# A change to a kernel

A Trainium2 kernel in Tile. Each change is traced through the code before it is run; then its result is given, and at the end why.

## The inputs

From the reference program:

~~~python
D_MODEL = 1024
BATCH = 1
SEQ = 512
DEPTH = 1
GRID_W = 64
CTX_LEN = 256
N_ADA = 6
DIFF_HEADS = 8
DIFF_DH = 64
Q_W = 2 * DIFF_HEADS * DIFF_DH
K_W = 2 * DIFF_HEADS * DIFF_DH
V_W = DIFF_HEADS * 2 * DIFF_DH
ATTN_OUT = V_W
Q_BLK = 128
ROPE_BASE = 10000.0
SGU_CHUNK = 128
SGU_GROUPS = 8
SGU_W = 1024
SGU_GROUP_W = SGU_W // SGU_GROUPS
Z_W = 2 * SGU_W
GATE_W = 2 * D_MODEL
IN_W = Q_W + K_W + V_W + Z_W + GATE_W
PEER_HEADS = 8
PEER_N_KEYS = 128
PEER_N_EXPERTS = PEER_N_KEYS * PEER_N_KEYS
PEER_TOPK = 16
PEER_PK_DIM = 128
PEER_Q_DIM = 2 * PEER_PK_DIM
PEER_BLK = 128
RMS_EPS = 1e-6
kernel_name = 'hybrid_diffattn_sgu_peer_dit_layer'
_drawn_inputs = setup_inputs
def setup_inputs(seed: int = 0) -> dict:
    key = jax.random.key(seed)
    ks = jax.random.split(key, 28)
    D = D_MODEL
    def nrm(k, shape, scale):
        return jax.random.normal(k, shape, jnp.float32) * scale
    return {
        'x': nrm(ks[0], (BATCH, SEQ, D), 1.0),
        'c': nrm(ks[1], (BATCH, D), 1.0),
        'ctx': nrm(ks[2], (BATCH, CTX_LEN, D), 1.0),
        'c_ctx': nrm(ks[3], (D,), 1.0),
        'w_ada': nrm(ks[4], (DEPTH, D, N_ADA * D), 0.2 * D ** -0.5),
        'b_ada': nrm(ks[5], (DEPTH, N_ADA * D), 0.02),
        'g_pre_mix': 1.0 + nrm(ks[6], (DEPTH, D), 0.02),
        'g_post_mix': 1.0 + nrm(ks[7], (DEPTH, D), 0.02),
        'g_pre_ffn': 1.0 + nrm(ks[8], (DEPTH, D), 0.02),
        'g_post_ffn': 1.0 + nrm(ks[9], (DEPTH, D), 0.02),
        'w_in': nrm(ks[10], (DEPTH, D, IN_W), D ** -0.5),
        'b_gate': nrm(ks[11], (DEPTH, GATE_W), 0.02),
        'lambda_q1': nrm(ks[12], (DEPTH, DIFF_DH), 0.1),
        'lambda_k1': nrm(ks[13], (DEPTH, DIFF_DH), 0.1),
        'lambda_q2': nrm(ks[14], (DEPTH, DIFF_DH), 0.1),
        'lambda_k2': nrm(ks[15], (DEPTH, DIFF_DH), 0.1),
        'subln_g': 1.0 + nrm(ks[16], (DEPTH, 2 * DIFF_DH), 0.02),
        'sgu_ln_g': 1.0 + nrm(ks[17], (DEPTH, SGU_W), 0.02),
        'sgu_ln_b': nrm(ks[18], (DEPTH, SGU_W), 0.02),
        'sgu_w': nrm(ks[19], (DEPTH, SGU_GROUPS, SGU_CHUNK, SGU_CHUNK), SGU_CHUNK ** -0.5),
        'sgu_b': 1.0 + nrm(ks[20], (DEPTH, SGU_GROUPS, SGU_CHUNK), 0.02),
        'w_branch_attn': nrm(ks[21], (DEPTH, ATTN_OUT, D), ATTN_OUT ** -0.5),
        'w_branch_sgu': nrm(ks[22], (DEPTH, SGU_W, D), SGU_W ** -0.5),
        'w_out': nrm(ks[23], (DEPTH, D, D), D ** -0.5),
        'peer_w_query': nrm(ks[24], (DEPTH, D, PEER_HEADS * PEER_Q_DIM), D ** -0.5),
        'peer_sub_keys': nrm(ks[25], (DEPTH, 2, PEER_N_KEYS, PEER_PK_DIM), PEER_PK_DIM ** -0.5),
        'peer_u': nrm(ks[26], (DEPTH, PEER_N_EXPERTS, D), D ** -0.5),
        'peer_v': nrm(ks[27], (DEPTH, PEER_N_EXPERTS, D), D ** -0.5),
    }
def setup_inputs(seed=0):
    import zlib
    import numpy as np
    out = dict(_drawn_inputs(seed))
    spreads = {}
    factors = {'g_pre_mix': 6.108,
     'g_post_mix': 7.556,
     'g_pre_ffn': 2.878,
     'g_post_ffn': 8.0,
     'b_gate': 8.0,
     'lambda_q1': 4.827,
     'lambda_k1': 2.951,
     'lambda_q2': 8.0,
     'lambda_k2': 4.675,
     'subln_g': 8.0,
     'sgu_ln_g': 8.0,
     'sgu_ln_b': 8.0,
     'sgu_b': 8.0}
    for name, (base, spread) in spreads.items():
        noise = np.random.default_rng([zlib.crc32(name.encode()), seed]).standard_normal(out[name].shape)
        drawn = base * np.exp(spread * noise) if base else spread * noise
        out[name] = __import__('jax').numpy.asarray(drawn.astype(out[name].dtype))
    for name, factor in factors.items():
        out[name] = (out[name] * factor).astype(out[name].dtype)
    return out
~~~

## The kernel

This version passes the check below. Parts that the changes do not touch are left out, as marked.

~~~python
import math
from collections import deque
from contextlib import ExitStack
import numpy as np
import concourse.bacc as bacc
import concourse.bass as bass
import concourse.tile as tile
from concourse import mybir
from concourse.bass_utils import run_bass_kernel_spmd
from concourse.masks import make_identity
F32 = mybir.dt.float32
F32R = mybir.dt.float32r
# ... lines 13 to 18 left out
PSUM = bass.MemoryType.PSUM
DRAM = bass.MemoryType.DRAM
P = 128
D = 1024
T = 512
NX = 256
NC_ = 8
NT = 4
GRID_W = 64
TOPK = 16
NH = 8
EPS = 1e-6
LAM_INIT = 0.8 - 0.6 * math.exp(0.0)
NEG = -3.0e38
C_GPM, C_GPOM, C_GPF, C_GPOF, C_ADA, C_GATE, C_SUB = 0, 8, 16, 24, 32, 80, 96
N_COLS = 97
R_C, R_CC, R_LNG, R_LNB, R_SB, R_LAM = 0, 1024, 2048, 3072, 4096, 5120
N_ROWS = 5376
IDX_V, IDX_K, IDX_Q, IDX_ZU, IDX_ZV = 0, 8, 16, 24, 32
IDX_GS, IDX_BS, IDX_GA, IDX_BA, IDX_OUT, IDX_QRY = 40, 48, 56, 64, 72, 80
# ... lines 39 to 41 left out
TB = NB * P
# ... lines 43 to 46 left out
def body(ctx, nc, tc, a, out):
    cp = ctx.enter_context(tc.tile_pool(name="cp", bufs=1))
    sm = ctx.enter_context(tc.tile_pool(name="sm", bufs=4))
    dp = ctx.enter_context(tc.tile_pool(name="dp", bufs=1, space=DRAM))
    wp = ctx.enter_context(tc.tile_pool(name="wp", bufs=3))
    fs = ctx.enter_context(ExitStack())
    fp = fs.enter_context(tc.tile_pool(name="fp", bufs=1))
    hs = ExitStack()
    hp_ = hs.enter_context(tc.tile_pool(name="hp", bufs=1))
    ident = cp.tile([P, P], F32, name="ident")
    make_identity(nc, ident)
    ones = cp.tile([P, P], F32, name="ones")
    nc.vector.memset(ones, 1.0)
    mhalf = cp.tile([P, 1], F32, name="mhalf")
    nc.vector.memset(mhalf, -0.5)
    cols = cp.tile([P, N_COLS], F32, name="cols")
    nc.sync.dma_start(cols, a["cols"])
    xnew_d = dp.tile([NT, P, D], F32, name="xnew_d")
    gS_d = dp.tile([SPILL, P, TB], F32, name="gS_d")
    G_d = dp.tile([NBLK // GCH, P, TB, GCH], F32, name="G_d")
    def rsqrt(o, x, scale, eps):
        n = o.shape[-1]
        nc.vector.tensor_scalar(o, x, scale, eps, op0=ALU.mult, op1=ALU.add)
        nc.gpsimd.tensor_tensor(o, o, mhalf.to_broadcast([P, n]), op=ALU.pow)
    def bcast_row(dst, off, n):
# ... lines 72 to 90 stand in the diff
            yield "w", IDX_GS + n
        for n in range(4):
            yield "w", IDX_GA + n
        for n in range(8):
            yield "a", 16 + 2 * n
            yield "w", IDX_BS + n
            yield "a", 17 + 2 * n
        for n in range(4, 8):
            yield "w", IDX_GA + n
        for i, n in enumerate(LAST):
            yield "a", 32 + 2 * i
            yield "w", IDX_BA + n
            yield "a", 33 + 2 * i
        for i in range(8):
            yield "w", IDX_OUT + i
        us = iter(range(n_ahead))
        for k, kind in enumerate(("q", "w")):
            for _ in range(U_START[k]):
                yield "u", next(us)
            for i in range(16):
                yield kind, IDX_QRY + i
                if i % 4 in U_QRY[k]:
                    yield "u", next(us)
        for b in us:
            yield "u", b
        for b in range(NBLK):
            if b >= SPILL and b + AHEAD < NBLK:
                yield "u", b + AHEAD
            yield "v", b
# ... lines 120 to 126 stand in the diff
    RAWS, SPLITS = 4, 3
    state = {"load": 0, "split": 0}
    def w_load(i):
        kind, n = order[i]
        src = {"w": lambda: a["w"][n], "w2": lambda: a["w"][n], "q": lambda: a["w"][n], "a": lambda: a["wada"][n], "u": lambda: a["uT"][n],
               "v": lambda: a["uv"][n * P:(n + 1) * P, D:]}[kind]()
        r = wp.tile([P, D], F32, name="w_raw", tag="w_raw", bufs=RAWS)
        nc.sync.dma_start(r, src)
        raws[i] = r
    def w_split(i):
        r = raws.pop(i)
        if order[i][0] == "a":
            ready[i] = r
            return
        if order[i] in dest:
# ... lines 142 to 145 left out
        nc.scalar.activation(hi, r, AF.Copy)
        ready[i] = (hi, lo)
        lows.append((i, lo, r, hi))
        if not hold[0]:
            w_low()
    def w_low(upto=None):
        while lows and (upto is None or lows[0][0] <= upto):
            i, lo, r, hi = lows.popleft()
            eng = nc.gpsimd if order[i] in on_pool else nc.vector
            eng.tensor_tensor(lo, r, hi.bitcast(F32), op=ALU.subtract)
    def w_ahead(loads, splits):
        while state["load"] < min(loads, len(order)):
            w_load(state["load"])
            state["load"] += 1
        while state["split"] < min(splits, len(order)):
            w_split(state["split"])
            state["split"] += 1
    def w_get(kind, n, splits=SPLITS):
        i = place[kind, n]
        w_ahead(i + RAWS, i + splits)
        w_low(i)
        return ready.pop(i)
    def mm3(ps, lh, ll, rh, rl, first, last):
        nc.tensor.matmul(ps, lh, rh, start=first, stop=False)
        nc.tensor.matmul(ps, lh, rl, start=False, stop=False)
        nc.tensor.matmul(ps, ll, rh, start=False, stop=last)
    hT = [hp_.tile([P, NC_, T], F32R, name=f"hT{k}") for k in range(2)]
    vnat = fp.tile([P, 6, D], F32, name="vnat", tag="big_a")
    zu_d = dp.tile([8, P, T], F32, name="zu_d")
    gs_d = dp.tile([5, P, T], F32, name="gs_d")
    ga_d = dp.tile([4, P, T], F32, name="ga_d")
    rc_d = dp.tile([1, NX], F32, name="rc_d")
    rows_d = dp.tile([4, D], F32, name="rows_d")
    mod = cp.tile([P, 2, 48], F32, name="mod")
    sil = [fp.tile([P, D], F32, name="sil0")]
    att = ExitStack()
    ap_ = att.enter_context(tc.tile_pool(name="attn1", bufs=1))
    hcT = [ap_.tile([P, NC_, NX], F32R, name=f"hcT{k}") for k in range(2)]
    ET = mybir.EngineType
    by_hand = {ET.Pool, ET.DVE, ET.Activation, ET.PE}
# ... lines 186 to 225 stand in the diff
                nc.scalar.activation(cn[i], cn[i], AF.Square, accum_out=rc[:, i:i + 1])
# ... lines 227 to 255 stand in the diff
                            q = slice(i * P, i * P + P)
                            p = pv[half * tiles + i]
                            mm3(p, src[0][:, c, q], src[1][:, c, q], wh[:, r], wl[:, r], c == 0, c == NC_ - 1)
                            if c == NC_ - 1:
                                d = vnat[:, row0 + i, r]
                                if i % 2:
                                    nc.scalar.activation(d, p, AF.Copy)
# ... lines 263 to 308 stand in the diff
            tc.tile_pool(name="psp", bufs=2, space=PSUM) as psp, tc.tile_pool(name="psb", bufs=1, space=PSUM) as psb:
        lamr = a1.tile([P, 256], F32, name="lamr")
        bcast_row(lamr, R_LAM, 256)
        ld = a1.tile([P, 64], F32, name="ld")
        le = a1.tile([P, 2], F32, name="le")
        for k in range(2):
            nc.vector.scalar_tensor_tensor(ld, lamr[:, k * 128:k * 128 + 64], 1.0, lamr[:, k * 128 + 64:k * 128 + 128],
                                           op0=ALU.mult, op1=ALU.mult, accum_out=le[:, k:k + 1])
        nc.scalar.activation(le, le, AF.Exp)
        nlam = a1.tile([P, 1], F32, name="nlam")
        nc.vector.tensor_tensor(nlam, le[:, 1:2], le[:, 0:1], op=ALU.subtract)
        nc.vector.tensor_scalar_add(nlam, nlam, -LAM_INIT)
        ropeC = a1.tile([P, T], F32, name="ropeC")
        nc.sync.dma_start(ropeC, a["rope"][0])
        ropeS = a1.tile([P, T], F32, name="ropeS")
# ... lines 324 to 330 left out
        own = (slice(0, 64), slice(64, 128))
        def hi_lo(hi, lo, src, eng=nc.vector):
            nc.scalar.activation(hi, src, AF.Copy)
            eng.tensor_tensor(lo, src, hi.bitcast(F32), op=ALU.subtract)
        def proj(j):
            ks[j] = a2.tile([P, 2, 2, T + NX], F32R, name="ks")
            for part in (2, 0, 1):
                if part != 1:
                    wh, wl = w_get("w", (IDX_K, None, IDX_Q)[part] + j)
                src, n = (hcT, NX) if part == 1 else (hT, T)
                ps = psp.tile([P, 512], F32, name="ps_proj")
                for c in range(NC_):
                    w = slice(c * P, c * P + P)
                    mm3(ps[:, :n], wh[:, w], wl[:, w], src[0][:, c], src[1][:, c], c == 0, c == NC_ - 1)
                    if c < NC_ - 1:
                        yield n / T
                later.append(lambda j=j, part=part, ps=ps: parts(j, part, ps))
                if part == 1:
                    yield n / T
                    continue
                raw = a2.tile([P, T], F32, name="rp_raw")
                nc.scalar.activation(raw, ps, AF.Copy)
                sw = a2.tile([P, T], F32, name="rp_sw", bufs=1)
                nc.vector.stream_shuffle(sw, raw, [(k + 16) % 32 for k in range(32)])
                (ENG_QR if part else ENG_KR).tensor_tensor(raw, raw, ropeC, op=ALU.mult)
                nc.vector.tensor_tensor(sw, sw, ropeS, op=ALU.mult)
                nc.vector.tensor_tensor(raw, raw, sw, op=ALU.add)
                raws_[j, part] = raw
                yield n / T
        def parts(j, part, ps):
            if part == 1:
                for h in range(2):
                    o, x = own[h], own[1 - h]
                    hi_lo(ks[j][o, 0, h, T:], ks[j][o, 1, h, T:], ps[o, :NX])
                    nc.sync.dma_start(ks[j][x, :, h].bitcast(F32), ks[j][o, :, h].bitcast(F32))
                return
            raw = raws_.pop((j, part))
            if part == 0:
                for h in range(2):
                    hi_lo(ks[j][own[h], 0, h, :T], ks[j][own[h], 1, h, :T], raw[own[h]], ENG_KL)
                return
            qs[j] = a2.tile([P, 2, T], F32R, name="qs")
            ql = a2.tile([P, T], F32R, name="ql", bufs=1)
            for h in range(2):
                o, x = own[h], own[1 - h]
                hi_lo(qs[j][o, h], ql[o], raw[o], ENG_QL)
                nc.sync.dma_start(qs[j][x, h].bitcast(F32), ql[o].bitcast(F32))
        def plain(w, dst):
            wh, wl = w_get("w", w)
            ps = psp.tile([P, 512], F32, name="ps_proj")
            for c in range(NC_):
                w = slice(c * P, c * P + P)
                mm3(ps, wh[:, w], wl[:, w], hT[0][:, c], hT[1][:, c], c == 0, c == NC_ - 1)
# ... lines 384 to 390 stand in the diff
            for h in range(2):
                for n in range(3):
                    k = slice(n * 256, n * 256 + 256)
                    for m in range(2):
                        nc.tensor.matmul(ps[:, h, k], qs[j][:, h, q], ks[j][:, m, h, k], start=m == 0, stop=m == 1)
            mx = sm.tile([P, 2], F32, name="mx")
            nc.vector.reduce_max(mx, ps, axis=AX.X)
            nc.vector.tensor_scalar_mul(mx, mx, -0.125)
            E = a2.tile([P, 2, T + NX], F32, name="E")
            z = sm.tile([P, 2], F32, name="z", bufs=10)
            for h in range(2):
                nc.scalar.activation(E[:, h], ps[:, h], AF.Exp, bias=mx[:, h:h + 1], scale=0.125,
                                     accum_out=z[:, h:h + 1])
            rz = sm.tile([P, 2], F32, name="rz", bufs=10)
            nc.vector.reciprocal(rz, z)
            w = sm.tile([P, 1], F32, name="wz")
            nc.vector.scalar_tensor_tensor(w, z[:, 0:1], nlam, rz[:, 1:2], op0=ALU.mult, op1=ALU.mult)
            nc.vector.scalar_tensor_tensor(E[:, 0], E[:, 1], w, E[:, 0], op0=ALU.mult, op1=ALU.add)
            return E, rz
        st = {}
        def av_t(j, t, E, rz):
# ... lines 412 to 415 left out
            nc.scalar.activation(aT[:, 0:3], pt[:, 0:3], AF.Copy)
            nc.vector.tensor_copy(aT[:, 3:6], pt[:, 3:6])
            return j, t, aT, rz
        def av(j, t, aT, rz):
# ... lines 420 to 424 left out
            for k in range(6):
                nc.tensor.matmul(po[:, t], aT[:, k], vnat[:, k, j * P:j * P + P], start=k == 0, stop=k == 5)
            nc.vector.tensor_copy(st["rz"][:, t:t + 1], rz[:, 0:1])
            junk = a2.tile([P, P], F32, name="o_j")
            nc.scalar.activation(junk, po[:, t], AF.Square, scale=rz[:, 0:1], accum_out=st["ss"][:, t:t + 1])
            if t == NT - 1:
                r = sm.tile([P, NT], F32, name="o_r", bufs=2)
                rsqrt(r, st["ss"], 1.0 / P, EPS)
                nc.vector.tensor_tensor(r, r, st["rz"], op=ALU.mult)
                for u in range(NT):
                    nc.vector.tensor_scalar_mul(onat[:, u, j * P:j * P + P], po[:, u], r[:, u:u + 1])
        for _ in proj(0):
            pass
        for f in later:
# ... lines 439 to 445 stand in the diff
            for t in range(NT):
                cur = (j, t) + scores(j, t)
                for f in later:
# ... lines 449 to 455 stand in the diff
                    if u is None:
                        break
# ... lines 458 to 464 stand in the diff
                prev = cur
        plain(*plains.pop(0))
        prev = av_t(*prev)
        plain(*plains.pop(0))
        av(*prev)
    mg = [fp.tile([P, NC_, T], F32R, name="mg0", tag="big_a"), None]
    with tc.tile_pool(name="sg1", bufs=1) as s1, tc.tile_pool(name="sg2", bufs=2) as s2:
        vln = s1.tile([P, NT, D], F32, name="vln", tag="x16")
        lng = s1.tile([P, D], F32, name="lng")
        lnb = s1.tile([P, D], F32, name="lnb")
        sgb = s1.tile([P, 8, P], F32, name="sgb")
        wsT = s1.tile([P, 8, P], F32, name="wsT")
        big = [s1.tile([P, NC_, T], F32R, name=f"sT{k}", tag=f"big{k}") for k in range(2)]
        with tc.tile_pool(name="pz", bufs=1, space=PSUM) as pzp, tc.tile_pool(name="pu", bufs=2, space=PSUM) as pu:
            us = {}
            def z_u(g):
                us[g] = s2.tile([P, T], F32, name="u_g", bufs=3)
                nc.sync.dma_start(us[g], zu_d[g])
# ... lines 483 to 486 left out
            for half in range(2):
                pz = [pzp.tile([P, 512], F32, name=f"pz{t}") for t in range(NT)]
                for c2 in range(4):
                    wh, wl = w_get("w", IDX_ZV + half * 4 + c2)
                    if half == 0 and c2 == 2:
                        bcast_row(lng, R_LNG, D)
                        bcast_row(lnb, R_LNB, D)
                        bcast_row(sgb.rearrange("p a b -> p (a b)"), R_SB, D)
                        nc.sync.dma_start(wsT, a["wsT"])
                    for cc in range(2):
                        c = c2 * 2 + cc
                        r = slice(cc * 512, cc * 512 + 512)
                        for t in range(NT):
                            q = slice(t * P, t * P + P)
                            mm3(pz[t], hT[0][:, c, q], hT[1][:, c, q], wh[:, r], wl[:, r], c == 0, c == NC_ - 1)
# ... lines 502 to 504 left out
                for t in range(NT):
                    nc.scalar.activation(vln[:, t, half * 512:half * 512 + 512], pz[t], AF.Gelu,
                                         accum_out=zs[:, t, half:half + 1])
            for t in range(NT):
                v = vln[:, t]
                s = sm.tile([P, 1], F32, name="ln_s")
                nc.vector.tensor_tensor(s, zs[:, t, 0:1], zs[:, t, 1:2], op=ALU.add)
                nc.vector.tensor_scalar_mul(s, s, -1.0 / D)
                junk = s2.tile([P, D], BF16, name="ln_j", bufs=1)
                ss = sm.tile([P, 1], F32, name="ln_ss")
                nc.scalar.activation(junk, v, AF.Square, bias=s, accum_out=ss)
                rsqrt(ss, ss, 1.0 / D, 1e-5)
                nc.vector.tensor_scalar(v, v, s, ss, op0=ALU.add, op1=ALU.mult)
                (nc.gpsimd if t < LN_POOL else nc.vector).tensor_tensor(v, v, lng, op=ALU.mult)
                nc.vector.tensor_tensor(v, v, lnb, op=ALU.add)
            gates = {}
            def product(w, src, name):
                wh, wl = w_get("w", w)
                pg = pu.tile([P, T], F32, name=name)
                for c in range(NC_):
                    w = slice(c * P, c * P + P)
                    mm3(pg, wh[:, w], wl[:, w], src[0][:, c], src[1][:, c], c == 0, c == NC_ - 1)
                return pg
            def gate_logits(k, n, away=None):
                pg = product((IDX_GS, IDX_GA)[k] + n, hT, "ps_g")
                g = gates[k, n] = s2.tile([P, T], F32, name="gate", bufs=6)
                nc.scalar.activation(g, pg, AF.Copy)
                if away is not None:
                    nc.sync.dma_start(away, gates.pop((k, n)))
            def gate(k, n, away):
# ... lines 535 to 538 left out
                nc.scalar.activation(gates[k, n], gates[k, n], AF.Sigmoid, bias=cols[:, b:b + 1])
                return gates.pop((k, n))
            def mix(g):
                u = us.pop(g)
# ... lines 543 to 546 left out
                nc.vector.tensor_tensor(m, pm, sgb[:, g:g + 1].to_broadcast([P, NT, P]), op=ALU.add)
                mf = m.rearrange("p a b -> p (a b)")
                nc.vector.tensor_tensor(mf, mf, u, op=ALU.mult)
                nc.scalar.activation(big[0][:, g], mf, AF.Copy)
                nc.vector.tensor_tensor(big[1][:, g], mf, big[0][:, g].bitcast(F32), op=ALU.subtract)
# ... lines 552 to 560 left out
            def ada_late(i):
                w = w_get("a", i)
                junk = s2.tile([P, D], BF16, name="ln_j", bufs=1)
                nc.vector.scalar_tensor_tensor(junk, w, 1.0, sil[0], op0=ALU.mult, op1=ALU.mult,
                                               accum_out=mod[:, 0, i:i + 1])
            for n in range(8):
                ada_late(16 + 2 * n)
                g = gate(0, n, gs_d)
                py = product(IDX_BS + n, big, "ps_m")
                nc.vector.tensor_tensor(msgu[:, n], py, g, op=ALU.mult)
# ... lines 571 to 573 left out
            nc.vector.tensor_scalar_mul(subg, cols[:, C_SUB:C_SUB + 1], 1.0 - LAM_INIT)
            for j in range(NH):
# ... lines 576 to 578 left out
                nc.scalar.activation(oT[0][:, j], po, AF.Copy, scale=subg)
                nc.vector.scalar_tensor_tensor(oT[1][:, j], po, subg, oT[0][:, j].bitcast(F32),
                                               op0=ALU.mult, op1=ALU.subtract)
# ... lines 582 to 584 left out
            for i, n in enumerate(LAST):
# ... lines 586 to 589 left out
                nc.vector.tensor_tensor(g, py, g, op=ALU.mult)
                nc.vector.tensor_tensor(g, g, msgu[:, n], op=ALU.add)
                nc.scalar.activation(mg[0][:, n], g, AF.Copy)
                nc.vector.tensor_tensor(mg[1][:, n], g, mg[0][:, n].bitcast(F32), op=ALU.subtract)
            m = mod[:, 0]
            nc.vector.tensor_tensor(m[:, 16:], m[:, 16:], cols[:, C_ADA + 16:C_ADA + 48], op=ALU.add)
            nc.vector.tensor_tensor(m[:, 16:24], m[:, 16:24], cols[:, C_GPOM:C_GPOM + 8], op=ALU.mult)
            nc.vector.scalar_tensor_tensor(m[:, 32:40], m[:, 32:40], 1.0, cols[:, C_GPF:C_GPF + 8],
                                           op0=ALU.add, op1=ALU.mult)
            nc.vector.tensor_tensor(m[:, 40:48], m[:, 40:48], cols[:, C_GPOF:C_GPOF + 8], op=ALU.mult)
# ... lines 600 to 602 left out
            nc.scalar.activation(mrow, pm, AF.Copy)
            nc.sync.dma_start(rows_d.rearrange("k (c p) -> (k c) p", p=P), mrow)
    hs.close()
    late = ctx.enter_context(tc.tile_pool(name="late", bufs=1, side="right"))
# ... lines 607 to 610 left out
    psu = ctx.enter_context(tc.tile_pool(name="psu", bufs=2, space=PSUM))
    ctx.enter_context(tc.manual_schedule(engines=by_hand))
    with tc.tile_pool(name="o1", bufs=1) as o1, tc.tile_pool(name="o2", bufs=2) as o2:
# ... lines 614 to 621 left out
        with tc.tile_pool(name="py", bufs=1, space=PSUM) as pyp:
            y, xt, yn, ss = {}, {}, {}, {}
            wo = []
            def product_y(c, tiles):
                wh, wl = wo[c]
                for t in tiles:
                    q = slice(t * P, t * P + P)
                    for half in range(2):
                        r = slice(half * 512, half * 512 + 512)
                        mm3(y[t][:, r], mg[0][:, c, q], mg[1][:, c, q], wh[:, r], wl[:, r], c == 0, c == NC_ - 1)
            def norm_y(t):
# ... lines 633 to 636 left out
                nc.scalar.activation(yn[t], y[t], AF.Square, accum_out=r1)
                rsqrt(r1, r1, 1.0 / D, EPS)
                nc.vector.scalar_tensor_tensor(yn[t], y.pop(t), r1, rowt["gg1"], op0=ALU.mult, op1=ALU.mult)
            def x_new(t):
                nc.vector.tensor_tensor(xt[t], xt[t], yn[t], op=ALU.add)
                nc.sync.dma_start(xnew_d[t], xt[t])
                ss[t] = sm.tile([P, 1], F32, name="ss2")
                nc.scalar.activation(yn[t], xt[t], AF.Square, accum_out=ss[t])
                rsqrt(ss[t], ss[t], 1.0 / D, EPS)
            def norm_h2(t):
                nc.vector.scalar_tensor_tensor(yn[t], xt[t], ss[t], rowt["gsc2"], op0=ALU.mult, op1=ALU.mult)
                nc.vector.tensor_tensor(yn[t], yn[t], rowt["sh2"], op=ALU.add)
            def turn_h2(t):
# ... lines 650 to 652 left out
                q = slice(t * P, t * P + P)
                nc.scalar.activation(h2B[0][:, :, q], pt, AF.Copy)
                nc.vector.tensor_tensor(h2B[1][:, :, q], pt, h2B[0][:, :, q].bitcast(F32), op=ALU.subtract)
            for t in range(2):
                y[t] = pyp.tile([P, D], F32, name=f"py{t}")
            for c in range(NC_):
                wo.append(w_get("w", IDX_OUT + c, 2 if c == NC_ - 1 else SPLITS))
# ... lines 660 to 673 left out
            w_ahead(place["u", 1] + RAWS, place["u", 1] + 2)
# ... lines 675 to 680 left out
    ring = ctx.enter_context(tc.tile_pool(name="ring", bufs=AHEAD + 2))
    ge = ctx.enter_context(tc.tile_pool(name="ge", bufs=1))
    acc = [ge.tile([P, D], F32, name=f"acc{t}") for t in range(NA)]
    def u_pass(b, w=None):
        wh, wl = w or w_get("u", b)
        ps = psu.tile([P, TB], F32, name="ps_u")
        for c in range(NC_):
            w = slice(c * P, c * P + P)
            mm3(ps, wh[:, w], wl[:, w], h2B[0][:, c], h2B[1][:, c], c == 0, c == NC_ - 1)
        g = ring.tile([P, TB], F32, name="gS")
        nc.scalar.activation(g, ps, AF.Gelu)
# ... lines 692 to 715 left out
    def dot(t, k, g):
        act = sm.tile([P, 1], F32, name="act")
        junk = ge.tile([P, D], BF16, name="dj")
        nc.vector.scalar_tensor_tensor(junk, g[:, :D], 1.0, h2A[t - NB], op0=ALU.mult, op1=ALU.mult, accum_out=act)
        return t, k, g, act
    def accumulate(t, k, g, act):
        nc.scalar.activation(act, act, AF.Gelu)
        nc.vector.tensor_tensor(act, act, gate[:, t, k:k + 1], op=ALU.mult)
        if k == 0:
            nc.vector.tensor_scalar_mul(acc[t - NB], g[:, D:], act)
        else:
            nc.vector.scalar_tensor_tensor(acc[t - NB], g[:, D:], act, acc[t - NB], op0=ALU.mult, op1=ALU.add)
    def gather_end(left=0):
        while len(pend) > left:
            accumulate(*pend.pop(0))
    def gather_step():
        gather_end(1)
        if len(coming) == LEAD or (coming and not steps):
            pend.append(dot(*coming.pop(0)))
        if steps:
            coming.append(fetch(*steps.pop(0)))
    def gather_to(share):
        while steps and n_steps - len(steps) < n_steps * share:
            gather_step()
    gS = {}
    with tc.tile_pool(name="k1", bufs=1, side="right") as k1:
# ... lines 742 to 752 left out
        def top16(v, ix, src, n):
            rp = k1.tile([P, P], F32, name="rp", bufs=2)
            nc.vector.max(v[:, 0:8], src)
            nc.vector.match_replace(rp[:, :n], v[:, 0:8], src, NEG)
            nc.vector.max(v[:, 8:16], rp[:, :n])
            nc.vector.max_index(ix[:, 0:8], v[:, 0:8], src)
            nc.vector.max_index(ix[:, 8:16], v[:, 8:16], rp[:, :n])
        def sides(n, t):
            s = S.pop((n, t))
            for i in range(4):
                top16(val[t][:, n * 4 + i], idx[t][:, n * 4 + i], s[:, i], P)
                yield 1.1
        def merge(t, pool, ef):
            v = val[t].rearrange("p (h s) k -> p h s k", s=2)
            nc.vector.tensor_tensor(val[t], val[t], rq[t].unsqueeze(2).to_broadcast([P, 16, TOPK]), op=ALU.mult)
            cand = k1.tile([P, NH, 112], F32, name="cand")
            for lo, n0, n1, o in ((0, 4, 16, 0), (4, 12, 4, 64)):
                nc.vector.tensor_tensor(
                    cand[:, :, o:o + n0 * n1].rearrange("p h (i j) -> p h i j", j=n1),
                    v[:, :, 0, lo:lo + n0].unsqueeze(3).to_broadcast([P, NH, n0, n1]),
                    v[:, :, 1, 0:n1].unsqueeze(2).to_broadcast([P, NH, n0, n1]), op=ALU.add)
            yield 1.5
            best = k1.tile([P, NH, TOPK], F32, name="best")
            pos = k1.tile([P, NH, TOPK], U32, name="pos")
            for h in range(NH):
                top16(best[:, h], pos[:, h], cand[:, h], 112)
                yield 1.0
            g = gate[:, t].rearrange("p (h k) -> p h k", h=NH)
            nc.vector.tensor_tensor(g, best, best[:, :, 0:1].to_broadcast([P, NH, TOPK]), op=ALU.subtract)
            ij = k1.tile([P, 2, NH, TOPK], F32, name="ij")
            t0 = k1.tile([P, NH, TOPK], U32, name="t0")
            t1 = k1.tile([P, NH, TOPK], F32, name="t1")
# ... lines 785 to 788 left out
            nc.vector.scalar_tensor_tensor(ij[:, 0], ij[:, 1], -12.0, t1, op0=ALU.add, op1=ALU.max)
            yield 1.1
            nc.vector.tensor_scalar(t1, ij[:, 0], 4.0, 48.0, op0=ALU.mult, op1=ALU.add)
            nc.vector.scalar_tensor_tensor(t1, ij[:, 0], 16.0, t1, op0=ALU.mult, op1=ALU.min)
            nc.vector.tensor_copy(ij[:, 1], pos)
            nc.vector.tensor_tensor(ij[:, 1], ij[:, 1], t1, op=ALU.subtract)
            idxf = k1.tile([P, 16, TOPK], F32, name="idxf")
            nc.vector.tensor_copy(idxf, idx[t])
            yield 1.1
            nc.scalar.activation(g, g, AF.Exp)
            for p in range(2):
                for hh in range(0, NH, 4):
# ... lines 801 to 805 left out
                    nc.vector.tensor_tensor(eq, eq, iv.unsqueeze(2).to_broadcast([P, 4, TOPK, TOPK]), op=ALU.mult)
                    nc.vector.reduce_sum(ef[:, p, hh:hh + 4], eq, axis=AX.X)
                    yield 3.4
                if p == 0:
                    z = sm.tile([P, NH], F32, name="gz")
                    nc.vector.reduce_sum(z, g, axis=AX.X)
                    nc.vector.reciprocal(z, z)
                    nc.vector.tensor_tensor(g, g, z.unsqueeze(2).to_broadcast([P, NH, TOPK]), op=ALU.mult)
                    yield 0.6
            if t >= NB:
                e = k1.tile([P, NH, TOPK], F32, name="e")
                nc.vector.scalar_tensor_tensor(e, ef[:, 0], 128.0, ef[:, 1], op0=ALU.mult, op1=ALU.add)
                nc.vector.tensor_copy(eidx[:, t - NB].rearrange("p (h k) -> p h k", h=NH), e)
            yield 0.3
# ... lines 820 to 826 left out
        def rest(t):
            efs[t] = k1.tile([P, 2, NH, TOPK], F32, name="ef", bufs=2)
            yield from merge(t, k1, efs[t])
            done.add(t)
        def advance(us):
            while us > 0 and any(todo):
                q = todo[0] or todo[1]
                d = next(q[0], None)
# ... lines 835 to 839 left out
        with tc.tile_pool(name="pq", bufs=1, space=PSUM) as pq, \
                tc.tile_pool(name="kq", bufs=2, side="right") as k2:
# ... lines 842 to 844 left out
            for t in range(NA):
                for half in range(2):
# ... lines 847 to 850 left out
                    sl = slice(half * 4, half * 4 + 4)
                    nc.scalar.activation(hA[t][0][:, sl], pT, AF.Copy)
                    nc.vector.tensor_tensor(hA[t][1][:, sl], pT, hA[t][0][:, sl].bitcast(F32), op=ALU.subtract)
            def h2T(k, c, t):
                return h2B[k][:, c, t * P:t * P + P] if t < NB else hA[t - NB][k][:, c]
            def scores_of(n, qn, tiles):
                ready_q = None
                for t in tiles + [None]:
                    if ready_q is not None:
# ... lines 860 to 864 left out
                        nc.scalar.activation(S[n, u], psc, AF.Copy)
                        todo[0].append(sides(n, u))
                        if n == 3:
                            todo[1].append(rest(u))
                    if t is not None:
# ... lines 870 to 873 left out
                        nc.scalar.activation(qT, pT, AF.Copy)
                        ready_q = t, qT
                        for i in range(4):
                            junk = k2.tile([P, P], F32, name=f"qj{i % 2}", bufs=1)
                            ss = rq[t][:, n * 4 + i:n * 4 + i + 1]
                            nc.scalar.activation(junk, qn[t][:, i], AF.Square, accum_out=ss)
                        if n == 3:
                            nc.gpsimd.tensor_scalar(rq[t], rq[t], 1.0 / P, EPS, op0=ALU.mult, op1=ALU.add)
                            nc.gpsimd.tensor_tensor(rq[t], rq[t], mhalf.to_broadcast([P, 16]), op=ALU.pow)
                    yield
            behind = iter(())
            for k, (kind, tiles) in enumerate((("q", [NB, 0]), ("w", [1, 2]))):
                for n in range(4):
                    ps = {t: pq.tile([P, 512], F32, name=f"ps_q{i}{n % 2}") for i, t in enumerate(tiles)}
                    for c2 in range(4):
                        wh, wl = w_get(kind, IDX_QRY + n * 4 + c2)
                        for cc in range(2):
                            c = c2 * 2 + cc
                            r = slice(cc * 512, cc * 512 + 512)
                            for t in tiles:
                                mm3(ps[t], h2T(0, c, t), h2T(1, c, t), wh[:, r], wl[:, r], c == 0, c == NC_ - 1)
                        next(behind, None)
# ... lines 896 to 899 left out
                    for t in tiles:
                        qn[t] = k2.tile([P, 4, P], F32, name="qn", bufs=4)
                        nc.scalar.activation(qn[t], ps[t].rearrange("p (a b) -> p a b", b=P), AF.Copy)
# ... lines 903 to 906 left out
        with tc.tile_pool(name="pg", bufs=3, space=PSUM) as pgp, tc.tile_pool(name="k2", bufs=2, side="right") as k2:
            stg = {}
            pks, oas, obs = {}, {}, {}
            def picks_of(t):
                while t not in pks:
                    while t not in done:
                        advance(1.0)
                    ef = efs.pop(t)
# ... lines 915 to 919 left out
                    nc.scalar.activation(pks[t], pt, AF.Copy)
                return pks[t]
            def one_hots_a(t, o):
                pk = picks_of(t)
                oa = oas[t, o] = k2.tile([P, 8, P], F32, name="oh_a", bufs=3)
                for i in range(8):
                    k = o * 8 + i
                    nc.scalar.activation(oa[:, i], iota, AF.Square, scale=-1.0, bias=pk[:, 1, k:k + 1])
                nc.scalar.activation(oa, oa, AF.Relu, scale=-1.0, bias=ones[:, 0:1])
            def one_hots_b(t, o):
# ... lines 930 to 932 left out
                for i in range(8):
                    nc.vector.tensor_scalar(ob[:, i], iota, pk[:, 0, t0 + i:t0 + i + 1], pk[:, 2, t0 + i:t0 + i + 1],
                                            op0=ALU.is_equal, op1=ALU.mult)
            def gate_matrix(t, o):
                oa, ob = oas.pop((t, o)), obs.pop((t, o))
                if o % 2 == 0:
                    stg[0] = k2.tile([P, NBLK // GCH, 16, GCH], F32, name="stg")
                for q in range(2):
# ... lines 941 to 944 left out
                    nc.scalar.activation(stg[0][:, :, tt:tt + 4].rearrange("p c t g -> p t c g"),
                                         pG.rearrange("p t (c g) -> p t c g", g=GCH), AF.Copy)
# ... lines 947 to 951 left out
            while 0 not in done:
# ... lines 953 to 976 left out
    with tc.tile_pool(name="e1", bufs=2, side="right") as e1, \
            tc.tile_pool(name="po", bufs=1, space=PSUM) as pop:
        gg2 = e1.tile([P, D], F32, name="gg2", bufs=1)
        def finish(t, src, xn):
            ss = sm.tile([P, 2], F32, name="ss3")
            junk = e1.tile([P, D], BF16, name="dj2", bufs=1)
# ... lines 983 to 1013 left out
        def v_pass(b, wh, wl, ah, al, ts, halves=range(2)):
# ... lines 1015 to 1021 left out
        hold[0] = True
# ... lines 1023 to 1073 left out
def rope_tables():
# ... lines 1075 to 1077 left out
    rows, cols = (t // GRID_W).astype(f), (t % GRID_W).astype(f)
# ... lines 1079 to 1086 left out
def kernel(x, c, ctx, c_ctx, w_ada, b_ada, g_pre_mix, g_post_mix, g_pre_ffn, g_post_ffn,
# ... lines 1088 to 1090 left out
    A = np.asarray
    x, ctx = A(x)[0], A(ctx)[0]
# ... lines 1093 to 1135 left out
~~~

## The check

Each version is built for the chip and then run in the instruction-level simulator with its race detector on. The run must end, and the outputs must be finite and agree with the reference within bounds. A version can fail by a data race, a semaphore race, a deadlock, NaN or inf, wrong values, a read of memory that it has not written, or a refusal by the build. The simulator fills memory that was never written with NaN and refuses most reads of bytes that still belong to an earlier tile. Tile gives a tile its slot at its first write; tiles of one tag take their slots in the order in which the code first writes them, while other ready work may be reordered; a deadlock over slots is found when the kernel is built.

## Change 1, to the kernel above

~~~diff
--- before.py
+++ after.py
@@ -72,19 +72,24 @@
         nc.sync.dma_start(dst, a["rows"][:, off:off + n].to_broadcast([P, n]))
     U_START, U_QRY = (2, 0), ((1, 3), (1, 3))
     n_ahead = SPILL + AHEAD
+    EARLY = 4
+    PLAIN_AT = (1, 3, 5)
     LAST = (4, 5, 6, 7, 0, 1, 2, 3)
     def plan():
-        for kind in ("w", "w2"):
-            for i in range(8):
-                yield kind, IDX_V + i
+        for i in range(8):
+            yield "w", IDX_V + i
+        for g in range(EARLY):
+            yield "w", IDX_ZU + g
+        for i in range(8):
+            yield "w2", IDX_V + i
+        plains = iter([IDX_ZU + g for g in range(EARLY, 8)] + [IDX_GS + n for n in range(5)])
         for j in range(NH):
             yield "w", IDX_Q + j
             yield "w", IDX_K + j
-            if j:
-                yield "w", IDX_ZU + j - 1
-        yield "w", IDX_ZU + 7
-        for n in range(5):
-            yield "w", IDX_GS + n
+            if j and j - 1 in PLAIN_AT:
+                yield "w", next(plains)
+        for n in plains:
+            yield "w", n
         for i in range(8):
             yield "w", IDX_ZV + i
         for n in range(5, 8):
@@ -120,7 +125,7 @@
     order = list(plan())
     place = {k: i for i, k in enumerate(order)}
     assert len(place) == len(order)
-    on_pool = ({("w", IDX_V + i) for i in (1, 2, 3, 5, 6, 7)} | {("w", IDX_K + i) for i in range(16)}
+    on_pool = ({("w", IDX_K + i) for i in range(16)}
                | {("w", IDX_QRY + i) for i in range(16)} | {("q", IDX_QRY + i) for i in range(0, 16, 2)})
     dest, ready, raws = {}, {}, {}
     lows, hold = deque(), [False]
@@ -186,40 +191,67 @@
     with tc.manual_schedule(engines=by_hand), tc.tile_pool(name="st0", bufs=1) as s0, tc.tile_pool(name="st0w", bufs=4) as s0w:
         xT = s0.tile([P, NC_, T], F32, name="xT")
         cT = s0.tile([P, NC_, NX], F32, name="cT")
-        for c in range(0, NC_, 2):
-            nc.sync.dma_start(xT[:, c:c + 2], a["xT"][:, c:c + 2])
         sil.append(s0.tile([P, D], F32, name="sil1"))
         bcast_row(sil[0], R_C, D)
         sca = s0.tile([P, 2, 8], F32, name="sca")
         rb = [s0.tile([P, n], F32, name=f"rb{n}") for n in (T, NX)]
         ws, cn = {}, []
-        def ada_load(c):
+        def ada_load(c, k):
             for i in (8 + c, c):
-                ws[i] = s0w.tile([P, D], F32, name="ada_w", bufs=8)
-                nc.sync.dma_start(ws[i], a["wada"][i])
-        ada_load(0)
+                ws[k, i] = s0w.tile([P, D], F32, name="ada_w", bufs=8)
+                nc.sync.dma_start(ws[k, i], a["wada"][i])
+        ada_load(0, 0)
+        for c in range(0, NC_, 2):
+            nc.sync.dma_start(xT[:, c:c + 2], a["xT"][:, c:c + 2])
         w_ahead(1, 0)
-        ada_load(1)
+        ada_load(1, 0)
+        w_ahead(2, 0)
+        ada_load(2, 0)
+        w_ahead(3, 0)
+        def dots(c, k):
+            for i in (8 + c, c):
+                junk = s0w.tile([P, D], BF16, name="ada_j", bufs=1)
+                nc.vector.scalar_tensor_tensor(junk, ws.pop((k, i)), 1.0, sil[k], op0=ALU.mult, op1=ALU.mult,
+                                               accum_out=mod[:, k, i:i + 1])
+            both = mod[:, k, c:16:8]
+            nc.vector.tensor_tensor(both, both, cols[:, C_ADA + c:C_ADA + 16:8], op=ALU.add)
+            nc.vector.scalar_tensor_tensor(sca[:, k, c:c + 1], mod[:, k, 8 + c:9 + c], 1.0, cols[:, C_GPM + c:C_GPM + c + 1],
+                                           op0=ALU.add, op1=ALU.mult)
+        def modulate(c, k):
+            src, dst = ((xT, hT), (cT, hcT))[k]
+            nc.vector.scalar_tensor_tensor(src[:, c], src[:, c], sca[:, k, c:c + 1], rb[k], op0=ALU.mult, op1=ALU.mult)
+            nc.scalar.activation(dst[0][:, c], src[:, c], AF.Identity, bias=mod[:, k, c:c + 1])
+        def modulate_low(c, k):
+            src, dst = ((xT, hT), (cT, hcT))[k]
+            nc.vector.scalar_tensor_tensor(dst[1][:, c], src[:, c], mod[:, k, c:c + 1], dst[0][:, c].bitcast(F32),
+                                           op0=ALU.add, op1=ALU.subtract)
         with tc.tile_pool(name="ps0", bufs=1, space=PSUM) as ps0:
-            ssq = s0.tile([P, T], F32, name="ssq")
+            nc.scalar.activation(sil[0], sil[0], AF.Silu)
+            dots(0, 0)
+            pss = [ps0.tile([P, 1], F32, name=f"pss{i}") for i in range(NT)]
             for c in range(NC_):
-                if c == 0:
-                    nc.scalar.activation(ssq, xT[:, 0], AF.Square)
-                    continue
-                sq = s0w.tile([P, T], F32, name="sq", bufs=2)
+                sq = s0w.tile([P, T], F32, name="sq", bufs=3)
                 nc.scalar.activation(sq, xT[:, c], AF.Square)
-                nc.vector.tensor_tensor(ssq, ssq, sq, op=ALU.add)
-            pss = ps0.tile([P, NT], F32, name="pss")
+                for i in range(NT):
+                    nc.tensor.matmul(pss[i], sq[:, i * P:i * P + P], ones[:, 0:1], start=c == 0, stop=c == NC_ - 1)
+            rx = s0.tile([P, NT], F32, name="rx")
             for i in range(NT):
-                nc.tensor.matmul(pss[:, i:i + 1], ssq[:, i * P:i * P + P], ones[:, 0:1], start=True, stop=True)
-            nc.scalar.activation(sil[0], sil[0], AF.Silu)
-            rx = s0.tile([P, NT], F32, name="rx")
-            nc.vector.tensor_scalar(rx, pss, 1.0 / D, EPS, op0=ALU.mult, op1=ALU.add)
+                nc.vector.tensor_scalar(rx[:, i:i + 1], pss[i], 1.0 / D, EPS, op0=ALU.mult, op1=ALU.add)
             nc.gpsimd.tensor_tensor(rx, rx, mhalf.to_broadcast([P, NT]), op=ALU.pow)
+            hold[0] = True
+            w_ahead(3, 1)
             pr = ps0.tile([P, T], F32, name="prb")
             for i in range(NT):
                 nc.tensor.matmul(pr[:, i * P:i * P + P], rx[:, i:i + 1].to_broadcast([P, P]), ident, start=True, stop=True)
             nc.scalar.activation(rb[0], pr, AF.Copy)
+            w_low()
+            dots(1, 0)
+            modulate(0, 0)
+            modulate_low(0, 0)
+        bcast_row(sil[1], R_CC, D)
+        for i in range(2):
+            cn.append(vnat[:, NT + i])
+            nc.sync.dma_start(cn[i], a["ctx"][i])
         def ctx_norm():
             rc = s0.tile([P, 2], F32, name="rc")
             for i in range(2):
@@ -227,29 +259,12 @@
             rsqrt(rc, rc, 1.0 / D, EPS)
             nc.sync.dma_start(rc_d.rearrange("o (i p) -> p (o i)", p=P), rc)
             nc.sync.dma_start(rb[1], rc_d.to_broadcast([P, NX]))
-            nc.scalar.activation(sil[1], sil[1], AF.Silu)
-        def dots(c, k):
-            for i in (8 + c, c):
-                junk = s0w.tile([P, D], BF16, name="ada_j", bufs=1)
-                nc.vector.scalar_tensor_tensor(junk, ws[i], 1.0, sil[k], op0=ALU.mult, op1=ALU.mult,
-                                               accum_out=mod[:, k, i:i + 1])
-            both = mod[:, k, c:16:8]
-            nc.vector.tensor_tensor(both, both, cols[:, C_ADA + c:C_ADA + 16:8], op=ALU.add)
-            nc.vector.scalar_tensor_tensor(sca[:, k, c:c + 1], mod[:, k, 8 + c:9 + c], 1.0, cols[:, C_GPM + c:C_GPM + c + 1],
-                                           op0=ALU.add, op1=ALU.mult)
-        def norm(c, k):
-            nc.gpsimd.tensor_tensor((xT, cT)[k][:, c], (xT, cT)[k][:, c], rb[k], op=ALU.mult)
-        def modulate(c, k):
-            src, dst = ((xT, hT), (cT, hcT))[k]
-            nc.scalar.activation(src[:, c], src[:, c], AF.Identity, bias=mod[:, k, c:c + 1], scale=sca[:, k, c:c + 1])
-            nc.scalar.activation(dst[0][:, c], src[:, c], AF.Copy)
-            nc.gpsimd.tensor_tensor(dst[1][:, c], src[:, c], dst[0][:, c].bitcast(F32), op=ALU.subtract)
         with tc.tile_pool(name="psv", bufs=1, space=PSUM) as psv:
             def v_part(kind, src, tiles, row0, ahead):
                 pv = [psv.tile([P, 512], F32, name=f"pv{i}") for i in range(2 * tiles)]
                 for c in range(NC_):
+                    wh, wl = w_get(kind, IDX_V + c)
                     ahead(c)
-                    wh, wl = w_get(kind, IDX_V + c)
                     for half in range(2):
                         r = slice(half * 512, half * 512 + 512)
                         for i in range(tiles):
@@ -263,46 +278,54 @@
                                 else:
                                     nc.vector.tensor_copy(d, p)
             def ahead_x(c):
-                if c == 0:
-                    norm(0, 0)
-                    dots(0, 0)
-                    modulate(0, 0)
-                    w_ahead(3, 1)
-                    norm(1, 0)
-                    bcast_row(sil[1], R_CC, D)
-                    for i in range(2):
-                        cn.append(vnat[:, NT + i])
-                        nc.sync.dma_start(cn[i], a["ctx"][i])
-                if c + 2 < NC_:
-                    ada_load(c + 2)
-                w_ahead(c + 4, 0)
-                if c == 0:
+                if c + 3 < NC_:
+                    ada_load(c + 3, 0)
+                elif c < NC_ - 1:
+                    ada_load(c + 3 - NC_, 1)
+                if c == 1:
                     nc.sync.dma_start(cT, a["ctxT"])
-                if c >= 3:
-                    modulate(c - 3, 1)
-                if c + 1 < NC_:
-                    dots(c + 1, 0)
-                if c + 2 < NC_:
-                    norm(c + 2, 0)
-                if c >= 2:
-                    norm(c - 2, 1)
                 if c + 1 < NC_:
                     modulate(c + 1, 0)
-                if c == 1:
+                    w_low()
+                    modulate_low(c + 1, 0)
+                else:
+                    w_low()
+                if c + 2 < NC_:
+                    dots(c + 2, 0)
+                if c == 2:
+                    nc.scalar.activation(sil[1], sil[1], AF.Silu)
+                if c == 3:
                     ctx_norm()
-                if c >= 1:
-                    dots(c - 1, 1)
-                w_ahead(c + 4, c + 3)
+                if c == NC_ - 2:
+                    dots(0, 1)
+            def chain_ctx(c):
+                if c + 2 < NC_:
+                    ada_load(c + 2, 1)
+                if c + 1 < NC_:
+                    dots(c + 1, 1)
+                modulate(c, 1)
+                modulate_low(c, 1)
+            def early(g):
+                wh, wl = w_get("w", IDX_ZU + g)
+                w_low()
+                ps = psv.tile([P, 512], F32, name=f"pv{4 + g % 4}")
+                for c in range(NC_):
+                    w = slice(c * P, c * P + P)
+                    mm3(ps, wh[:, w], wl[:, w], hT[0][:, c], hT[1][:, c], c == 0, c == NC_ - 1)
+                chain_ctx(g)
+                o = s0w.tile([P, T], F32, name="sq", bufs=3)
+                nc.scalar.activation(o, ps, AF.Copy)
+                nc.sync.dma_start(zu_d[g], o)
             def ahead_ctx(c):
-                if c == 0:
-                    norm(NC_ - 2, 1)
-                    norm(NC_ - 1, 1)
-                    modulate(NC_ - 3, 1)
-                    modulate(NC_ - 2, 1)
-                    dots(NC_ - 1, 1)
-                    modulate(NC_ - 1, 1)
+                w_low()
+                if c + EARLY < NC_:
+                    chain_ctx(c + EARLY)
             v_part("w", hT, NT, 0, ahead_x)
+            for g in range(EARLY):
+                early(g)
             v_part("w2", hcT, 2, NT, ahead_ctx)
+        w_low()
+        hold[0] = False
     onat = fp.tile([P, NT, D], F32, name="onat", tag="big_b")
     with att, tc.tile_pool(name="at1", bufs=1) as a1, tc.tile_pool(name="at2", bufs=2) as a2, \
             tc.tile_pool(name="pss", bufs=1, space=PSUM) as pss, \
@@ -384,7 +407,7 @@
             o = a2.tile([P, T], F32, name="plain")
             nc.scalar.activation(o, ps, AF.Copy)
             nc.sync.dma_start(dst, o)
-        plains = [(IDX_ZU + g, zu_d[g]) for g in range(8)] + [(IDX_GS + n, gs_d[n]) for n in range(5)]
+        plains = [(IDX_ZU + g, zu_d[g]) for g in range(EARLY, 8)] + [(IDX_GS + n, gs_d[n]) for n in range(5)]
         def scores(j, t):
             ps = pss.tile([P, 2, T + NX], F32, name="ps_s")
             q = slice(t * P, t * P + P)
@@ -439,7 +462,7 @@
             f()
         later.clear()
         AV_AT = 1.4
-        PER = 6.6
+        PER = {True: 6.6, False: 5.2}
         prev = None
         for j in range(NH):
             units = proj(j + 1) if j + 1 < NH else iter(())
@@ -449,7 +472,8 @@
                     f()
                 later.clear()
                 got, done_t = 0, False
-                while t < 3 and got < PER:
+                full = j in PLAIN_AT
+                while (t < 3 or not full) and got < PER[full]:
                     if got > AV_AT and prev is not None and not done_t:
                         prev, done_t = av_t(*prev), True
                     u = next(units, None)
@@ -458,7 +482,7 @@
                     got += u
                 if prev is not None and not done_t:
                     prev = av_t(*prev)
-                if t == 3 or j + 1 == NH:
+                if t == 3 and full or j + 1 == NH:
                     plain(*plains.pop(0))
                 if prev is not None:
                     av(*prev)
~~~

### Trace

1. Hunks in order.
 - Plan: `EARLY = 4`, `PLAIN_AT = (1, 3, 5)`, and a new weight order: V "w", ZU 0-3, V "w2", then Q/K with plains after j = 2, 4, 6, then the remaining plains.
 - `on_pool`: the V weights' low parts move to the Vector engine.
 - st0 start: `ws` keyed by (k, i); new `dots`, `modulate`, `modulate_low`. The squares' sum goes through four PSUM tiles `pss0..3`, `sq` gets bufs=3, `hold[0] = True`.
 - `ctx_norm` and the old helpers: Silu of `sil[1]` moves out; `norm` is removed.
 - `v_part`: `w_get` now comes before `ahead(c)`.
 - `ahead_x`, `chain_ctx`, `early`, `ahead_ctx`: new interleave, PSUM `pv4..7`, `zu_d[0..3]`, hold released at the end.
 - `plains`: starts at `EARLY`.
 - Attention loop: `PER` is a table, `full = j in PLAIN_AT`, projection units may run at t = 3, plain runs at t = 3 on full heads and on every trip of head 7.

2. Does the weight order match use? Stage 0 uses V 0-7, `early(0..3)`, then w2 0-7, as planned. `proj(j)` gets Q j at part 2 and K j at part 0, matching. Head j=1 runs `proj(2)` and then one plain, which matches the plain yielded after K2; 3 and 5 do likewise. Head 7 runs four plains and two follow the loop: 3+4+2 = 9, against 4+5 = 9 entries. Closed.

3. Can held low parts stall the weight ring? `w_get` calls `w_ahead(i + RAWS, i + splits)` and then `w_low(i)`. At i=1 the loads reach raw 4, which reuses raw 0's slot; its subtract was emitted by the `w_low()` in the `ps0` block. At i=7 raw 10 reuses raw 6, which is likewise done. Lows i+1 and i+2 are emitted by `w_low()` in `ahead_x`, `early` and `ahead_ctx`. The hi/lo allocation lines are left out, so their slot counts are not judged.

4. Is each `ada_w` tile loaded before `dots` and freed in time? Before the loop, columns 0, 1, 2 are loaded (6 of 8 slots) and dots 0 and 1 are emitted. `ahead_x(0)` loads 3 (8 tiles) and runs dots 2. `ahead_x(1)` loads 4 into column 0's slots, already read. `ahead_x(4)` loads 7 and dots 6; trip 5 loads (0,1) and runs dots 7; trip 6 loads (1,1) and runs `dots(0, 1)`. `chain_ctx(0)` loads column 2 and does `dots(1, 1)`, whose data came in trip 6; `chain_ctx(6)` does dots 7, loaded at `chain_ctx(5)`. Closed.

5. Who writes `hT` before the V matmuls? `modulate(0, 0)` and its low part precede the loop; trip c emits column c+1 before the matmuls of column c, and trip 7 needs none. `hcT` columns 0-3 come from `early`, and 4-7 from `ahead_ctx(0..3)`, each before its matmul. `sil[1]` is loaded by `bcast_row` and passed through Silu at c=2, before `dots(0, 1)` at c=6. `rb[1]` comes from `ctx_norm` at c=3. `cT` is loaded at c=1. Closed.

6. Do the PSUM tiles fit and accumulate soundly? In `ps0`, `pss0..3` and `prb` make five tiles of one bank each. The four interleaved groups each start with `start=c == 0`; the Trainium skill states that such a first matmul clears the written-bits of its whole bank, so separate tiles are needed and are present. `psv` holds `pv0..7`, 8 banks; `early` takes `pv4..7` and w2 takes `pv0..3`. Tile orders reuse of those names. Closed.

7. Are the new operands legal? `modulate` uses SBUF inputs with SBUF [P,1] scalars and `Identity` with a column bias. `modulate_low` adds `mod` and subtracts the fp32 view of the high part, which gives the same remainder as before. Pool never touches PSUM here: `pss[i]` is read by the Vector engine before `pow`. Space: `ssq` (2 KiB) is removed and a third `sq` (2 KiB) added. Closed.

8. Attention pacing. `proj` yields 8 units of 1.0 for Q, 8 of 1.0 for K and 8 of 0.5 for the context part: 24 yields, 20 units. On a full head, `got < 6.6` takes 7, 7, and at t=2 the last 2 ones plus 8 halves (6.0), then None ends it. Everything is issued by t=2.
 A non-full head uses `got < 5.2`: t=0 takes 6, t=1 takes 6 (12 yields), t=2 takes 4 ones and 3 halves (5.5, 19 yields), t=3 takes the last 5 halves. So the generator is exhausted and no matmul is dropped. But is the deferred work in `later` emitted in time?

9. `later.append(lambda j=j, part=part, ps=ps: parts(j, part, ps))` stands after the c loop of a part, so the append for part 1 happens on resuming from that part's seventh half. Yields 17-19 are its first three halves (t=2); yields 20-23 and then the append with yield 24 fall at t=3. Flushing occurs only here in the loop:
 `cur = (j, t) + scores(j, t)` then `for f in later: f()`.
 At t=3 that flush precedes the units loop, so the context closure is still queued when the trip ends. The remaining lines of the trip are `av_t`, `plain`, `av` and `prev = cur`; none flushes.

10. Follow head j=0, which is not in `(1, 3, 5)`. `units = proj(1)`. Part 2's closure (appended on the way to yield 8, t=1) is flushed at t=2; part 0's (yield 16, t=2) at t=3. Part 1's closure is appended after that flush. Next comes j=1, t=0: `scores(1, 0)` runs before the flush. Its n=2 trip uses `k = slice(512, 768)` and issues
 `nc.tensor.matmul(ps[:, h, k], qs[j][:, h, q], ks[j][:, m, h, k], ...)`.
 With T = 512, that is the context region `ks[1][:, m, h, T:]`.

11. Who has written it? The only engine writer of `ks[j][o, 0, h, T:]` and `[o, 1, h, T:]` is `parts(j, 1, ps)`, through `hi_lo`. The other halves come from the DMA `ks[j][x, :, h]` in the same branch. `parts(1, 0)` writes only `ks[1][own[h], 0/1, h, :T]`. So the region is unwritten, and so are the x halves of `:T`, which that same DMA fills.
 Does Tile's dependency tracking rescue this? It adds waits between accesses in traced order; the read is traced first, so the later write becomes write-after-read. No producer can be waited on.

12. Could older valid bytes stand there? `ks` comes from `a2` with bufs=2. `ks[0]` has the first slot, and `ks[1]` takes the second at its first write, so it has had no earlier `ks` contents. The bytes are either untouched (NaN) or belong to an earlier tile from the released st0 pools. The same late flush recurs after heads 2 and 4, where the slot holds an old head's keys. In the previous code every head finished its units by t=2, so the t=3 flush covered this.

13. Ranking: stage 0, the weight order and the PSUM use closed. The fault met first, on every schedule, is `scores(1, 0)` reading the context keys and the x halves of `ks[1]` before `parts(1, 1)` writes them. NaN in the scores would only be a consequence of that read. The forecast is a failure by a read of unwritten, or still foreign, memory.

Verdict before the run: it reads memory that it has not written, or goes out of bounds (chance of passing: 3 in 100).

### Result

The version read memory that it had not written, or went out of bounds.

~~~text
RuntimeError: Attempt to read data for sbuf tensor ks_1149 (id: 193) accessed memory that's potentially conflicting with
  - cT_110 (line 193, 
~~~

## Trying a fix

Steps 9 to 12 found this fault. `ks_1149` is the key tile that `scores` reads, and `cT_110`, from line 193, is a released stage 0 tile whose bytes it still meets. The rest is cut. Repair needs a flush after the units of t = 3.

~~~diff
--- before.py
+++ after.py
@@ -483,4 +483,8 @@
                 if prev is not None and not done_t:
                     prev = av_t(*prev)
+                if t == 3:
+                    for f in later:
+                        f()
+                    later.clear()
                 if t == 3 and full or j + 1 == NH:
                     plain(*plains.pop(0))
~~~

After the last five half units of a slower head, the context closure now runs before the next head's first `scores`, so both the context keys and the copied halves have producers. On full heads and head 7 the list is empty then. No tile is added, and `ps_proj` is read sooner. The remaining risk is a later fault that the refused read hid, perhaps in values or semaphores; it weighs little. Chance of passing: 88 in 100.

The patched version passed the check.

The run confirms that a flush after the units of t = 3 cures the fault; the patched version was not run on a chip. Both pacings and the new stage 0 stay. Less is traced between the context closure with its DMA and the next head's `scores` than in the kernel before the change: on a slower head only `av`, where `av_t` and `plain` stood too. A flush directly before `scores` at t = 0 would also serve; no run tried it.

## Why change 1 failed

The deciding rule follows from the code and from how Tile orders accesses: a deferred write must be flushed before its reader is traced, because Tile cannot make a read wait on a write traced later. Before the change, `PER = 6.6` and `while t < 3 and got < PER` took 7, 7 and 10 yields on every head that runs `proj`, so the flush at t = 3 always covered the context closure. On a chip (not run) the code alone gives keys of foreign bytes, so wrong scores.

The trace in hindsight. Steps 8 to 11 decided it: the 6, 6, 7, 5 split, the flush standing before the units loop at t = 3, and the single writer of the context keys. Recounted, 24 yields, 20 units, 5.5 at t = 2 and 9 plains are right. Step 12 is short in one place: "recurs after heads 2 and 4" leaves out head 6, which is also outside `PLAIN_AT` and still runs `proj(7)`; the right list is 2, 4 and 6. The result settles step 12's doubt between untouched bytes and an earlier tile's: they are an earlier tile's. Step 3 left the hi and lo slot counts unjudged because those lines are left out; the patched version keeps that stage and passes. The runs showed no second fault.

To carry over. When the pacing of a generator that queues deferred writes changes, count its yields per trip and check that its last append still comes before the last flush ahead of the first reader.
